# Layer with convolution, gated linear attention and product-key expert feed-forward

A Trainium2 kernel in raw Bass, and a series of changes to it. Each change is traced through the code, then its result is given.

The kernel takes 544 tokens, stored feature-major, through an input projection, a convolution branch beside four gated-linear-attention heads, an output projection with a norm, and a product-key expert layer with a second norm. Sync DMA streams weight tiles into `wraw`, the scalar engine rounds them to `wh`, GpSimd forms the remainder `wl`, and the tensor engine multiplies with these float32r parts. For the experts the vector engine picks 16 keys per head and writes one-hot matrices, the tensor engine turns them into gate matrices per token, and the scalar engine evicts these into two staging buffers `gst` and stores 17 chunks to DRAM, beside the hidden activations stored from `hb`. The sync engine later loads them back by group as `gt` and `hg`, the vector engine multiplies them, the tensor engine multiplies the results with the `v_t` weight tiles, and the vector engine adds those products into `acc`. Each engine runs its own stream, SBUF regions are reused at fixed offsets, and hand-counted semaphores order everything.

## The inputs

The reference program's inputs, by name, type and shape:

~~~text
x_prompt: float32 [1, 512, 2048]
x_sample: float32 [1, 32, 2048]
state_conv: float32 [1, 1, 30, 1024]
state_gla: float32 [1, 1, 4, 128, 256]
w_in: float32 [1, 2048, 5136]
conv_w: float32 [1, 31, 1024]
conv_b: float32 [1, 1024]
conv_ln_g: float32 [1, 1024]
conv_ln_b: float32 [1, 1024]
gla_gate_w: float32 [1, 16, 512]
gla_gate_b: float32 [1, 512]
gla_norm_g: float32 [1, 1024]
w_out: float32 [1, 2048, 2048]
ln1_g: float32 [1, 2048]
ln1_b: float32 [1, 2048]
peer_w_query: float32 [1, 2048, 2048]
peer_sub_keys: float32 [1, 8, 2, 128, 128]
peer_u: float32 [1, 16384, 2048]
peer_v: float32 [1, 16384, 2048]
ln2_g: float32 [1, 2048]
ln2_b: float32 [1, 2048]
~~~

## The kernel

This version passes the check below. Parts that the changes do not touch are left out, as marked.

~~~python
from contextlib import ExitStack
import numpy as np
import concourse.bass as bass
from concourse import mybir
from concourse.alu_op_type import AluOpType as ALU
F32 = mybir.dt.float32
F32R = mybir.dt.float32r
BF16 = mybir.dt.bfloat16
U32 = mybir.dt.uint32
I32 = mybir.dt.int32
ACT = mybir.ActivationFunctionType
AX = mybir.AxisListType.X
P = 128
TP, TS = 512, 32
T = TP + TS
TH = T // 2
D = 2048
KT = D // P
CONV, CW = 1024, 31
CT = CONV // P
NPAD = CW - 1
EXT = NPAD + TP + NPAD + TS
YL = EXT - NPAD
HEADS, DK, DV, RANK = 4, 128, 256, 16
TAU = 16.0
CH = 64
NC = TP // CH
PH, NKEY, TOPK = 8, 128, 16
TT = 5
EG = 8
NG = NKEY // EG
GC = 32
NGC = T // GC
EPS = 1e-5
ALPHA = 2.0 ** 0.25
AHEAD = 2
LEVELS = (32, 16, 8, 4, 2, 1)
class Counts:
    def __init__(self, eng):
        self.eng, self.base, self.loops = eng, {}, []
    def value(self, sem):
        v = self.base.get(sem.name, 0)
        for reg, per in self.loops:
            if per.get(sem.name, 0):
                v = reg * per[sem.name] + v
        return v
    def inc(self, ins, sem):
        ins.then_inc(sem, 1)
        self.base[sem.name] = self.base.get(sem.name, 0) + 1
    def done(self, ins, sem):
        self.inc(ins, sem)
        self.eng.wait_ge(sem, self.value(sem))
    def lag(self, ins, sem):
        self.inc(ins, sem)
        self.eng.wait_ge(sem, self.value(sem) - 1)
    def loop(self, n, per):
        return _Loop(self, n, per)
class _Loop:
    def __init__(self, c, n, per):
        self.c, self.n, self.per = c, n, {s.name: k for s, k in per.items()}
    def __enter__(self):
        self.fori = self.c.eng.Fori(0, self.n)
        reg = self.fori.__enter__()
        self.before = dict(self.c.base)
        self.c.loops.append((reg, self.per))
        return reg
    def __exit__(self, *e):
        self.c.loops.pop()
        if e[0] is None:
            for name in set(self.c.base) | set(self.per):
                got = self.c.base.get(name, 0) - self.before.get(name, 0)
                assert got == self.per.get(name, 0), (name, got, self.per.get(name, 0))
                self.c.base[name] = self.before.get(name, 0) + self.n * got
        return self.fori.__exit__(*e)
def program(nc, xT, w_in, w_f, w_out, w_q, u_t, v_t, conv_state, conv_w, conv_vec, gla_state,
# ... lines 76 to 78 left out
    with ctx:
        lo0 = -(-nc.sbuf_base // 32) * 32
        def at(name, shape, dt, off):
            return nc.alloc_sbuf_tensor_at(name, shape, dt, offset=lo0 + off)
        def sem(name):
            return ctx.enter_context(nc.semaphore(name))
        ROW = T * 4
# ... lines 86 to 88 left out
        TILE = KT * P * 4
# ... lines 90 to 126 left out
        hf = at("hf", [P, CT, T], F32, M1 + CT * ROW)
        E0 = M0 + CT * ROW
        ext = at("ext", [P, 2, EXT], F32, E0)
        csum1 = at("csum1", [P, T], F32, E0 + 2 * EXT * 4)
        csum2 = at("csum2", [P, T], F32, E0 + 2 * EXT * 4 + ROW)
        E1 = E0 + 2 * EXT * 4 + 2 * ROW
        cst = at("cst", [P, CT, NPAD], F32, E1)
        cpo = at("cpo", [P, 2, CT, NPAD], F32, E1 + CT * NPAD * 4)
        assert E1 + 3 * CT * NPAD * 4 <= M0 + 14 * ROW
        yb = [at("yb0", [P, YL], F32, S0 + 6016), at("yb1", [P, YL], F32, S0 + 8320)]
        yfb = at("yfb", [P, 2, T], F32, S0 + 10624)
        csq = at("csq", [P, 2, T], F32, M1 + 14 * ROW)
        yf = at("yf", [P, CT, T], F32, M1)
        sum1 = at("sum1", [P, T], F32, S0 + 9344)
        sum2 = at("sum2", [P, T], F32, S0 + 11520)
        sq = at("sq", [P, T], F32, S0 + 13696)
        tmp = [at(f"tmp{u}", [P, T], F32, S0 + 15872 + u * ROW) for u in range(2)]
        x2t = [at(f"x2t{u}", [P, T], F32, S0 + u * ROW) for u in range(4)]
        SC = 4
        qT = at("qT", [P, 2, T], F32, M0)
        skT = at("skT", [P, 2 * PH, P], F32, M0 + 2 * ROW)
        o = M1
        sc = at("sc", [P, SC, TT, P], F32, o); o += SC * TT * P * 4
        scw = at("scw", [P, TT, P], F32, o); o += TT * P * 4
        cand = at("cand", [P, TT, 256], F32, o); o += TT * 1024
        candw = at("candw", [P, TT, 256], F32, o); o += TT * 1024
        oh = at("oh", [P, TT, 16, 16], F32, o); o += TT * 1024
        sv = at("sv", [P, 2, TT, 16], F32, o); o += 640
        si = at("si", [P, 2, TT, 16], U32, o); o += 640
        sif = at("sif", [P, 2, TT, 16], F32, o); o += 640
        bs = at("bs", [P, TT, 16], F32, o); o += 320
        pos = at("pos", [P, TT, 16], U32, o); o += 320
        pab = at("pab", [P, 2, TT, 16], U32, o); o += 640
        pabf = at("pabf", [P, 2, TT, 16], F32, o); o += 640
        assert o <= M1 + KT * ROW, o - M1
        picks = at("picks", [P, 3, TT, PH, 16], F32, S0)
        gsum = at("gsum", [P, TT * PH], F32, S0 + 7680)
        picksT = at("picksT", [P, 3, T], F32, S0 + 7840)
        gate_p = [at(f"gate_p{a}", [P, T], F32, S0 + 14368 + a * ROW) for a in range(3)]
        hb = at("hb", [P, 2, 2, T], F32, M0)
        OH = 2 * 4 * P * 2
        gst = [at("gst0", [P, P, GC], F32, M0 + 4 * ROW), at("gst1", [P, P, GC], F32, M1 + 4 * OH)]
        part = at("part", [P, T], BF16, M1 + 4 * OH + P * GC * 4)
        oneA = [at(f"oneA{a}", [P, 2, 4, P], BF16, M1 + a * OH) for a in range(3)]
        oneB = at("oneB", [P, 2, 4, P], BF16, M1 + 3 * OH)
        Wh = [at(f"Wh{v}", [P, EG, T], F32R, X0 + v * KT * ROW) for v in range(2)]
        Wl = [at(f"Wl{v}", [P, EG, T], F32R, X0 + v * KT * ROW + EG * ROW) for v in range(2)]
        acc = at("acc", [P, KT, T], F32, M1)
        gt = at("gt", [P, NGC, EG, GC], F32, S0)
        hg = at("hg", [P, EG, T], F32, M0 + 4 * ROW)
        wt = [at(f"wt{v}", [P, T], F32, S0 + EG * ROW + v * ROW) for v in range(2)]
        fsum1 = at("fsum1", [P, T], F32, M0)
        fsum2 = at("fsum2", [P, T], F32, M0 + ROW)
        fsq = [at(f"fsq{u}", [P, T], F32, M0 + (2 + u) * ROW) for u in range(2)]
        ps = ctx.enter_context(nc.psum_tensor("ps", [P, 8, 512], F32))
        x_in = [sem(f"x_in{i}") for i in range(4)]
        consts_in, wf_in, keys_in = sem("consts_in"), sem("wf_in"), sem("sub_keys_in")
# ... lines 184 to 201 left out
            sem("conv_silu"), sem("mix_hi"), sem("head_mix_ready"),
            sem("conv_mix_ready"))
        yf_in = [sem("conv_back0"), sem("conv_back1")]
        r_s, rsq_s, rsq_u, rst_s, rmean_mm, x2n_s, x2a_s, x2h_s, x2_s, sc_set = (
            sem("residual_ready"), sem("residual_square"), sem("residual_square_used"), sem("norm1_sums"),
            sem("norm1_mean_mm"), sem("x2_normed"), sem("x2_scaled"), sem("x2_hi"), sem("x2_ready"),
            sem("score_pad_set"))
        inv_s, root_s = sem("inverse_variance"), sem("inverse_deviation")
        q_out, s_mm, s_out, topk_s, gd_s, ge_s, picks_s, pt_mm, pt_out = (
            sem("q_out"), sem("key_scores"), sem("key_scores_out"), sem("head_picked"), sem("gate_diff"),
            sem("gate_exp"), sem("picks_ready"), sem("picks_turned"), sem("picks_turned_out"))
        oneh, g_mm, g_out = sem("one_hots"), sem("g_mm"), sem("g_out")
        g_st, h_st = [sem("g_stored0"), sem("g_stored1")], [sem("h_stored0"), sem("h_stored1")]
        g_in, h_in = sem("g_group_in"), sem("h_group_in")
        h_out, w_s, y_add, acc_set = sem("gelu_out"), sem("w_ready"), sem("y_added"), sem("acc_set")
        wp_s, wh_s = sem("w_product"), sem("w_hi")
        n2_sq, n2_used, n2_st, n2_mm, n2_dve, n2_pool, n2_out, y_st = (
            sem("norm2_square"), sem("norm2_square_used"), sem("norm2_sums"), sem("norm2_mean_mm"),
            sem("norm2_by_dve"), sem("norm2_by_pool"), sem("norm2_out"), sem("y_stored"))
        POOL_K = range(2, KT, 3)
        NZ, NCV, NO, NQ = 6 * HEADS, 2 * CT, KT, 2 * PH
        A_OUT, A_Q, A_U = NZ + NCV, NZ + NCV + NO, NZ + NCV + NO + NQ
        BLK = 10
        assert BLK * HEADS == A_OUT and 2 * HEADS == CT
        A_V = A_U + NKEY
        U_A, U_B = 4, NGC
        U_C = NKEY // 4 - U_A - U_B
        halves = [slice(h * TH, (h + 1) * TH) for h in range(2)]
        e_state, e_sample = NPAD + TP, NPAD + TP + NPAD
        def n_conv(c):
            return BLK * (c // 2) + 2 * (c % 2)
        def n_head(h, j):
            return BLK * h + 4 + j
        chunks = [(c, c * CH, CH) for c in range(NC)] + [(NC, TP, TS)]
        def parts(a):
            return a.rearrange("p (h t) -> p h t", h=2)
        def zr(u):
            return ps[:, 2 * u:2 * u + 2, 0:TH]
        def yr(u):
            return ps[:, 4 + 2 * u:6 + 2 * u, 0:TH]
        def f(ap):
            return ap.bitcast(F32)
        block = ctx.enter_context(nc.Block())
        @block.sync
        def _(sp):
            def load(dst, src, s):
                sp.dma_start(dst, src).then_inc(s, 16)
            def tile(src, u):
                load(wraw[:, u], src, w_in_s[u])
            def pairs(w):
                return w.rearrange("(n u) p k c -> n u p k c", u=2)
# ... lines 253 to 257 left out
            tile(pairs(w_in)[0, 1], 1)
            for dst, src in ((ident, ident_in), (iota, iota_in), (cvec, conv_vec), (gb, gate_b), (ng, norm_g),
                             (lvec, ln_vec), (masks, masks_in), (gw, gate_w), (cwt, conv_w)):
                load(dst[:], src, consts_in)
            def stream(src, n0, i0, i1):
                s = pairs(src)
                with sp.Fori(0, i1 - i0) as i:
                    for u in range(2):
                        sp.wait_ge(wlo, i * 2 + (n0 + u - 1))
                        tile(s[bass.ds(i + i0, 1), u].rearrange("o p k c -> (o p) k c"), u)
            stream(w_in, 2, 1, (NZ + NCV) // 2)
            stream(w_out, A_OUT, 0, NO // 2)
            s = pairs(w_q)
            for u in range(2):
                sp.wait_ge(wlo, A_Q + u - 1)
                tile(s[0, u], u)
            sp.wait_ge(mm, A_Q)
            load(skT[:], sub_keys, keys_in)
            stream(w_q, A_Q + 2, 1, NQ // 2)
# ... lines 277 to 279 left out
            vs = v_t.rearrange("(g n u) p k c -> g n u p k c", u=2, n=EG // 2)
            def group_in(g):
                for dst, src, q in ((gt[:].rearrange("p c e t -> p c (e t)"), gsrc, g_in),
                                    (hg[:].rearrange("p (n u) t -> p n (u t)", u=2), hsrc, h_in)):
                    a = src[g] if isinstance(g, int) else src[bass.ds(g, 1)].rearrange("o p n q -> (o p) n q")
                    load(dst, a, q)
            def v_pairs(g, i0, i1):
                with sp.Fori(i0, i1) as i:
                    for u in range(2):
                        sp.wait_ge(wlo, (g * EG + (A_V - 1 + u)) + i * 2)
                        t = vs[bass.ds(g, 1), bass.ds(i, 1), u]
                        tile(t.rearrange("o q p k c -> (o q p) k c"), u)
            for v in range(2):
                sp.wait_ge(g_st[v], 16 * (NGC // 2 + 1))
            for v in range(2):
                sp.wait_ge(h_st[v], 16 * (EG // 4))
            group_in(0)
            with sp.Fori(0, NG - 1) as g:
                v_pairs(g, 0, EG // 4)
                sp.wait_ge(w_s, g * EG + EG)
                for v in range(2):
                    sp.wait_ge(h_st[v], 16 * (NKEY // 4))
                group_in(g + 1)
                v_pairs(g, EG // 4, EG // 2)
            with sp.Fori(NG - 1, NG) as g:
                v_pairs(g, 0, EG // 2)
            for k in range(0, KT, 2):
                sp.wait_ge(n2_out, k + 2)
                sp.dma_start(y_out[:, k:k + 2], acc[:, k:k + 2]).then_inc(y_st, 16)
            sp.wait_ge(y_st, 16 * (KT // 2))
        @block.gpsimd
        def _(pool):
            nc.gpsimd.memset(ones[:], 1.0).then_inc(ones_set, 1)
            def lo(n, u, freed):
                pool.wait_ge(whi, n + 1)
                if freed is not None:
                    pool.wait_ge(mm, freed)
                nc.gpsimd.tensor_tensor(wl[:, u], wraw[:, u], f(wh[:, u]), ALU.subtract).then_inc(wlo, 1)
            for u in range(2):
                lo(u, u, None)
            def lo_pairs(i0, i1):
                with pool.Fori(i0, i1) as i:
                    for u in range(2):
                        lo(i * 2 + u, u, i * 2 + (u - 1))
            lo_pairs(1, A_OUT // 2 + 1)
            for c in range(CT):
                pool.wait_ge(mixh_s, c + 3)
                nc.gpsimd.tensor_tensor(ml[:, c], yf[:, c], f(mh[:, c]), ALU.subtract).then_inc(mixc_s, 1)
            lo_pairs(A_OUT // 2 + 1, A_Q // 2 + 1)
            for k in range(KT):
                pool.wait_ge(x2h_s, k + 1)
                nc.gpsimd.tensor_tensor(xl[:, k], x2t[k % 4][:], f(xh[:, k]), ALU.subtract).then_inc(x2_s, 1)
            lo_pairs(A_Q // 2 + 1, A_V // 2 + 1)
            with pool.Fori(1, NKEY // 2) as i:
# ... lines 334 to 336 left out
            for i, k in enumerate(POOL_K):
                nc.gpsimd.tensor_tensor(acc[:, k], acc[:, k], fsum1[:], ALU.subtract).then_inc(n2_pool, 1)
                pool.wait_ge(n2_pool, 2 * i + 1)
                nc.gpsimd.tensor_tensor(acc[:, k], acc[:, k], fsum2[:], ALU.mult).then_inc(n2_pool, 1)
        @block.tensor
        def _(pe):
            mat = nc.tensor.matmul
            def job(u, n, ah, al, out, waits, first_k=None, ks=range(KT), begin=True, end=True):
                if begin:
                    pe.wait_ge(wlo, n + 1)
# ... lines 347 to 367 left out
            def mean_mm(s1, s2, b, wait, value, done):
                pe.wait_ge(wait, value)
                for j, s in enumerate((s1, s2)):
                    for i in range(2):
                        ins = mat(ps[:, b + 2 * j + i, 0:TH], ones[:], s[:, halves[i]], start=True, stop=True)
                ins.then_inc(done, 1)
            def conv_waits(c, gate):
                if c % 2:
                    return [(sg_s if gate else glu_s, c)]
                return [(z_out, 3 * c if gate else 3 * c - 1)] if c else []
            def conv_piece(h, i):
                if h + 1 == HEADS:
                    return
                c, gate, q = 2 * h + 2 + i // 8, i // 4 % 2, i % 4
                job(gate, n_conv(c) + gate, xh, xl, zr(gate), conv_waits(c, gate),
                    ks=range(4 * q, 4 * q + 4), begin=(q == 0), end=(q == 3))
            def gla(h):
# ... lines 385 to 443 left out
                pe.wait_ge(p_out, 2 * h + 1)
                mat(ps[:, 4, 0:DV], kdN[0:TS, NC], vN[0:TS, NC], start=True, stop=True).then_inc(p_mm, 1)
                conv_piece(h, 12)
                pe.wait_ge(qb_s, h + 1)
# ... lines 448 to 474 left out
            def w_out_k(k):
                if k >= CT:
                    pe.wait_ge(mix_s, 1 + (k >= 12))
                else:
                    pe.wait_ge(mixc_s, k + 1)
            for u in range(2):
                job(u, A_OUT + u, mh, ml, zr(u), [(stat_s, 1)], w_out_k, ks=range(CT, KT), end=False)
            for k in range(CT):
                for u in range(2):
                    job(u, A_OUT + u, mh, ml, zr(u), [], w_out_k, ks=range(k, k + 1), begin=False, end=(k == CT - 1))
            with pe.Fori(1, NO // 2) as i:
                for u in range(2):
                    job(u, i * 2 + (A_OUT + u), mh, ml, zr(u), [(r_s, i * 2 + (u - 1))])
            mean_mm(sum1, sum2, 4, rst_s, 1, rmean_mm)
            def x2_k(k):
                pe.wait_ge(x2_s, k + 1)
            def q_job(u, n):
                job(u, n + A_Q, xh, xl, zr(u), [(q_out, n - 1)])
            def key_scores(u, n):
                pe.wait_ge(q_out, n + 1)
                if not (isinstance(n, int) and n < 2):
                    pe.wait_ge(s_out, n - 1)
                for tt in range(TT):
                    m = P if tt < 4 else TS
                    o_ps = ps[0:m, 4 + 2 * u, tt * P:tt * P + P] if tt < 4 else ps[0:m, 5 + 2 * u, 0:P]
                    key = skT[:, n] if isinstance(n, int) else skT[:, bass.ds(n, 1)].rearrange("p o c -> p (o c)")
                    ins = mat(o_ps, qT[:, u, tt * P:tt * P + m], key, start=True, stop=True)
                ins.then_inc(s_mm, 1)
            for k in range(KT):
# ... lines 504 to 507 left out
            key_scores(0, 0)
            with pe.Fori(1, NQ // 2) as i:
                q_job(0, i * 2)
                key_scores(1, i * 2 - 1)
                q_job(1, i * 2 + 1)
                key_scores(0, i * 2)
            key_scores(1, NQ - 1)
            def u_tile(n, u):
                job(u, n + A_U, xh, xl, zr(u), [(h_out, n + 1)])
            def g_group(q, v, bank):
                pe.wait_ge(oneh, q + 1)
                pe.wait_ge(g_out, q + 1)
                for t in range(4):
                    o_ps = ps[:, bank, t * P:(t + 1) * P]
                    for a in range(3):
                        ins = mat(o_ps, oneB[:, v, t], oneA[a][:, v, t], start=(a == 0), stop=(a == 2))
                ins.then_inc(g_mm, 1)
            pe.wait_ge(q_out, NQ)
            with pe.Fori(0, U_A) as i:
                for w in range(4):
                    u_tile(i * 4 + w, w % 2)
            pe.wait_ge(picks_s, 1)
            pe.wait_ge(s_out, NQ)
            for a in range(3):
                for tt in range(TT):
                    m = P if tt < 4 else TS
                    src = picks[0:m, a, tt].rearrange("p h k -> p (h k)")
                    col = a * 4 * P + tt * P
                    dst = ps[:, 4 + a, tt * P:tt * P + m] if tt < 4 else ps[:, 7, a * TS:a * TS + m]
                    ins = nc.tensor.transpose(dst, src, ident[0:m, 0:m])
            ins.then_inc(pt_mm, 1)
            pe.wait_ge(pt_out, 1)
            with pe.Fori(0, U_B) as i:
                for w in range(4):
                    u_tile(i * 4 + (4 * U_A + w), w % 2)
                    for q in range(2):
                        g_group(i * 8 + (2 * w + q), q, 4 + (2 * w + q) % 4)
            with pe.Fori(0, U_C) as i:
                for w in range(4):
                    u_tile(i * 4 + (4 * (U_A + U_B) + w), w % 2)
            def v_products(v, u, d, e):
                for w, m in ((wh, Wh[v]), (wh, Wl[v]), (wl, Wh[v])):
                    for h in range(2):
                        ins = mat(yr(d)[:, h], w[:, u, d * EG + e], m[:, e, halves[h]],
                                  start=(e == 0 and w is wh and m is Wh[v]), stop=(e == EG - 1 and w is wl))
                return ins
            def v_tile(g, v, i, u):
                pe.wait_ge(wlo, (g * EG + (A_V + u + 1)) + i * 2)
                pe.wait_ge(w_s, g * EG + EG)
                for d in range(2):
                    pe.wait_ge(y_add, g * KT + (i * 4 + (2 * u + d + 1)))
                    for e in range(EG):
                        ins = v_products(v, u, d, e)
                    ins.then_inc(mm, 1)
            def v_group(g, v, i0=0):
                with pe.Fori(i0, EG // 2) as i:
                    for u in range(2):
                        v_tile(g, v, i, u)
# ... lines 566 to 576 left out
            v_group(1, 1)
            with pe.Fori(1, NG // 2) as g:
                for v in range(2):
                    v_group(g * 2 + v, v)
            mean_mm(fsum1, fsum2, 4, n2_st, 1, n2_mm)
        @block.scalar
        def _(a):
            C = Counts(a)
            go = nc.scalar.activation
            def hi(n, u, freed):
                a.wait_ge(w_in_s[u], n * 8 + (16 - 8 * u))
                if freed is not None:
                    a.wait_ge(mm, freed)
                go(wh[:, u], wraw[:, u], ACT.Copy).then_inc(whi, 1)
            a.sem_inc(g_out, 4)
            a.sem_inc(h_out, AHEAD)
            a.sem_inc(g_st[1], 16)
            for i in range(4):
                a.wait_ge(x_in[i], 16)
                go(xh[:, 4 * i:4 * i + 4], x_raw[:, 4 * i:4 * i + 4], ACT.Copy).then_inc(x_hi, 1)
            hi(0, 0, None)
            hi(1, 1, None)
            a.wait_ge(f_mm, 1)
            go(parts(flr[:]), ps[0:RANK, 4:6, 0:TH], ACT.Copy).then_inc(f_out, 1)
            a.wait_ge(consts_in, 16 * 9)
            def root(buf, n):
                a.wait_ge(inv_s, n + 1)
                go(buf[:], buf[:], ACT.Sqrt).then_inc(root_s, 1)
            def gla_state_in(h):
                a.dma_start(state[:, 0], gla_state[:, h]).then_inc(gs_in, 16)
# ... lines 607 to 609 left out
            def conv_value(c):
                n = n_conv(c)
                a.wait_ge(mm, n + 1)
                hi(n + 2, 0, None)
            def conv_gate(c):
                n, e = n_conv(c) + 1, c % 2
                a.wait_ge(mm, n + 1)
                if c >= 2:
                    a.wait_ge(yf_s, c - 1)
                go(ext[:, e, NPAD:NPAD + TH], ps[:, 2, 0:TH], ACT.Sigmoid)
                go(ext[:, e, NPAD + TH:e_state], ps[:, 3, 0:TP - TH], ACT.Sigmoid)
                go(ext[:, e, e_sample:EXT], ps[:, 3, TP - TH:TH], ACT.Sigmoid).then_inc(sg_s, 1)
                hi(n + 2, 1, None)
            def conv_square(c):
                a.wait_ge(yf_s, c + 1)
                a.dma_start(yf_dram[c], yfb[:, c % 2]).then_inc(yf_st, 16)
                go(csq[:, c % 2], yfb[:, c % 2], ACT.Square).then_inc(csq_s, 1)
# ... lines 627 to 680 left out
            for h in range(HEADS):
                for j in range(6):
# ... lines 683 to 686 left out
                    go(parts(z[:, j]), zr(j % 2), ACT.Silu if j >= 4 else ACT.Copy,
                       scale=DK ** -0.5 if j == 0 else 1.0).then_inc(z_out, 1)
                    hi(n + 2, j % 2, n + 1)
                    if j == 3:
# ... lines 691 to 727 left out
            def q_evict(u, n, hi_next):
                a.wait_ge(mm, n + (A_Q + 1))
                if not (isinstance(n, int) and n < 2):
                    a.wait_ge(s_mm, n - 1)
                go(parts(qT[:, u]), zr(u), ACT.Copy).then_inc(q_out, 1)
                if hi_next:
                    hi(n + (A_Q + 2), u, None)
            def score_evict(n, slot, first=False):
                a.wait_ge(s_mm, n + 1)
                if not first:
                    a.wait_ge(topk_s, n - (SC - 1))
                go(sc[:, slot, 0:4].rearrange("p q k -> p (q k)"), ps[:, 4 + 2 * (slot % 2), :], ACT.Copy)
                go(sc[0:TS, slot, 4], ps[0:TS, 5 + 2 * (slot % 2), 0:P], ACT.Copy).then_inc(s_out, 1)
            for n in range(SC):
                q_evict(n % 2, n, True)
                if n:
                    score_evict(n - 1, n - 1, True)
            with a.Fori(1, NQ // SC) as i:
                for j in range(SC):
                    q_evict(j % 2, i * SC + j, True)
                    score_evict(i * SC + (j - 1), (j - 1) % SC)
            score_evict(NQ - 1, SC - 1)
            def u_tile(n, w, first):
                a.wait_ge(mm, n + (A_U + 1))
                if w % 2 == 0 and not first:
                    a.wait_ge(h_st[w // 2], (n - w) * 4)
                C.done(go(parts(hb[:, w // 2, w % 2]), zr(w % 2), ACT.Gelu), h_out)
                hi(n + (A_U + 2), w % 2, None)
            def h_store(i, w):
                d = h_dram[bass.ds(i * 2 + w // 2, 1)] if not isinstance(i, int) else h_dram[2 * i + w // 2:2 * i + w // 2 + 1]
                a.dma_start(d.rearrange("o p u t -> (o p) u t"), hb[:, w // 2]).then_inc(h_st[w // 2], 16)
            def u_four(i, first=False):
                for w in range(4):
                    u_tile(i * 4 + w, w, first)
                    if w % 2:
                        h_store(i, w)
            C.base[h_out.name] = AHEAD
            u_four(0, True)
            with C.loop(U_A - 2, {h_out: 4}) as i:
                u_four(i + 1)
            a.wait_ge(gd_s, 1)
            go(picks[:, 0], picks[:, 0], ACT.Exp).then_inc(ge_s, 1)
            u_four(U_A - 1)
            a.wait_ge(pt_mm, 1)
            for j in range(3):
                go(picksT[:, j, 0:TP], ps[:, 4 + j, :], ACT.Copy)
            go(picksT[:, :, TP:T], ps[:, 7, 0:3 * TS].rearrange("p (a t) -> p a t", a=3), ACT.Copy).then_inc(pt_out, 1)
            def g_evict(c, b, q, stored):
                a.wait_ge(g_mm, c * 8 + (q + 1 + AHEAD))
                if q == 0 and stored is not None:
                    a.wait_ge(g_st[b], stored)
                C.done(go(gst[b][:, :, 4 * q:4 * q + 4].rearrange("p i t -> p t i"),
                          ps[:, 4 + q % 4, :].rearrange("p (t i) -> p t i", t=4), ACT.Copy), g_out)
            def u_and_g(c, b, stored=None):
                for w in range(4):
                    u_tile((c + U_A) * 4 + w, w, False)
                    if w % 2:
                        h_store(c + U_A, w)
                    for q in range(2):
                        g_evict(c, b, 2 * w + q, stored)
                d = g_dram[bass.ds(c, 1)].rearrange("o j i t -> (o j) i t") if not isinstance(c, int) else g_dram[c]
                a.dma_start(d, gst[b][:]).then_inc(g_st[b], 16)
            C.base[g_out.name] = 4
            u_and_g(0, 0)
            assert U_B % 2 == 1
            with C.loop(U_B // 2, {h_out: 8, g_out: 16}) as i:
                for b in (1, 0):
                    u_and_g(i * 2 + (2 - b), b, i * 16 + 16)
            with C.loop(U_C, {h_out: 4}) as i:
                u_four(i + (U_A + U_B))
            for e in range(EG):
                a.wait_ge(wp_s, e + 1)
                go(Wh[0][:, e], wt[e % 2][:], ACT.Copy).then_inc(wh_s, 1)
            with a.Fori(0, (NG - 1) * EG // 2) as i:
                for u in range(2):
                    hi(i * 2 + (A_V + u + 2), u, i * 4 + (A_V + 2 * u + 2))
            for m in range(EG):
                n = (NG - 1) * EG + m
                if m + 2 < EG:
                    hi(A_V + n + 2, m % 2, A_V + 2 * n + 2)
# ... lines 808 to 811 left out
                    go(fsq[k % 2][:], acc[:, k], ACT.Square).then_inc(n2_sq, 1)
            root(fsum2, HEADS + 2)
            for k in range(KT):
                if k in POOL_K:
                    a.wait_ge(n2_pool, 2 * POOL_K.index(k) + 2)
                else:
                    a.wait_ge(n2_dve, k + 1 - len([j for j in POOL_K if j < k]))
                go(acc[:, k], acc[:, k], ACT.Identity, scale=lvec[:, 2, k:k + 1],
                   bias=lvec[:, 3, k:k + 1]).then_inc(n2_out, 1)
            a.wait_ge(y_st, 16 * (KT // 2))
            a.wait_ge(st_out, 32 * HEADS)
            a.wait_ge(cst_out, 32)
            for v in range(2):
                a.wait_ge(g_st[v], 16 * (NGC // 2 + 1))
            for v in range(2):
                a.wait_ge(h_st[v], 16 * (NKEY // 4))
        @block.vector
        def _(v_):
            C = Counts(v_)
            tt_, ts_, stt_, cp = (nc.vector.tensor_tensor, nc.vector.tensor_scalar,
                                  nc.vector.scalar_tensor_tensor, nc.vector.tensor_copy)
            def one(ap):
                return ap.rearrange("p o t -> p (o t)")
            v_.sem_inc(y_add, AHEAD)
            C.base[y_add.name] = AHEAD
            v_.sem_inc(rsq_u, 1)
            C.base[rsq_u.name] = 1
            for i in range(4):
                s = slice(4 * i, 4 * i + 4)
                v_.wait_ge(x_hi, i + 1)
                C.inc(tt_(xl[:, s], x_raw[:, s], f(xh[:, s]), ALU.subtract), x_lo)
            v_.wait_ge(x_lo, 4)
            v_.wait_ge(f_mm, 1)
# ... lines 845 to 849 left out
            def blocks(ap, l):
                m = LEVELS[l]
                n = (TP if m == CH // 2 else T) // (2 * m)
                return ap[:, 0:n * 2 * m].rearrange("p (n two m) -> p n two m", two=2, m=m), n, m
            def gla(h):
                q, k = z[:, 0], z[:, 1]
                v_.wait_ge(gz_ra, h + 1)
                C.done(ts_(parts(bcum[:]), yr(0), gb[:, h:h + 1], 0.0, ALU.add, ALU.min), gz_rd)
                for e in range(2):
                    v_.wait_ge(csq_s, 2 * h + e + 1)
                    C.done(tt_(csum2[:], csum2[:], csq[:, e], ALU.add), dve)
                if h == HEADS - 1:
                    v_.sem_inc(cst_s, 1)
                v_.wait_ge(soft, h + 1)
                C.done(tt_(ke[0][:], bcum[:], qe[0][:], ALU.subtract), dve)
                C.done(nc.vector.tensor_tensor_scan(bcum[:], keep[:], ke[0][:], 0.0, ALU.mult, ALU.add), dve)
                def distances(l):
                    b, n, m = blocks(bcum, l)
                    d, _, _ = blocks(dist[l % 2], l)
                    mid = b[:, :, 0, m - 1:m].to_broadcast([P, n, m])
                    tt_(d[:, :, 0], mid, b[:, :, 0], ALU.subtract)
                    C.done(tt_(d[:, :, 1], b[:, :, 1], mid, ALU.subtract), dist_s)
# ... lines 872 to 936 left out
            def glu(c):
                e = c % 2
                v_.wait_ge(mm, n_conv(c) + 1)
                v_.wait_ge(sg_s, c + 1)
                for r, src in ((slice(NPAD, NPAD + TH), ps[:, 0, 0:TH]),
                               (slice(NPAD + TH, e_state), ps[:, 1, 0:TP - TH])):
                    tt_(ext[:, e, r], src, ext[:, e, r], ALU.mult)
                r = slice(e_sample, EXT)
                C.done(tt_(ext[:, e, r], ps[:, 1, TP - TH:TH], ext[:, e, r], ALU.mult), glu_s)
# ... lines 946 to 964 left out
            def norm_stats(n, s1, s2, t, sums):
                C.done(ts_(parts(s1[:]), sums(0), 1.0 / n, None, ALU.mult), dve)
                C.done(tt_(t[:], s1[:], s1[:], ALU.mult), dve)
                C.done(stt_(parts(s2[:]), sums(1), 1.0 / n, parts(t[:]), ALU.mult, ALU.subtract), dve)
                C.done(ts_(s2[:], s2[:], 0.0, EPS, ALU.max, ALU.add), dve)
                C.done(nc.vector.reciprocal(s2[:], s2[:]), inv_s)
                v_.wait_ge(root_s, C.base[inv_s.name])
# ... lines 972 to 1019 left out
            LOWEST = -3.0e38
# ... lines 1021 to 1034 left out
            for h in range(PH):
                for p in range(2):
                    v_.wait_ge(s_out, 2 * h + p + 1)
                    top16(sc[:, (2 * h + p) % SC], scw, sv[:, p], si[:, p], topk_s)
                C.done(cp(sif[:], si[:]), dve)
                s4 = [P, TT, 16, 16]
                C.done(tt_(cand[:].rearrange("p t (a b) -> p t a b", a=16),
                           sv[:, 0].unsqueeze(3).to_broadcast(s4), sv[:, 1].unsqueeze(2).to_broadcast(s4), ALU.add), dve)
                top16(cand, candw, bs, pos, dve)
                cp(picks[:, 0, :, h], bs[:])
                ts_(pab[:, 0], pos[:], 4, None, ALU.logical_shift_right)
                C.done(ts_(pab[:, 1], pos[:], 15, None, ALU.bitwise_and), dve)
                C.done(cp(pabf[:], pab[:]), dve)
                flat = [P, TT * 16, 16]
                oh3 = oh[:].rearrange("p t k a -> p (t k) a")
                for p in range(2):
                    at_ = pabf[:, p].rearrange("p t k -> p (t k)").unsqueeze(2).to_broadcast(flat)
                    C.done(tt_(oh3, at_, iota[:, 0:16].unsqueeze(1).to_broadcast(flat), ALU.is_equal), dve)
                    C.done(tt_(oh[:], oh[:], sif[:, p].unsqueeze(2).to_broadcast(s4), ALU.mult), dve)
                    C.done(nc.vector.tensor_reduce(picks[:, 1 + p, :, h], oh[:], AX, ALU.add), dve)
            g2 = picks[:, 0].rearrange("p t h k -> p (t h) k")
            C.done(cp(gsum[:], g2[:, :, 0]), dve)
            gs_b = gsum[:].unsqueeze(2).to_broadcast([P, TT * PH, 16])
            C.done(tt_(g2, g2, gs_b, ALU.subtract), gd_s)
            v_.wait_ge(ge_s, 1)
            C.done(nc.vector.tensor_reduce(gsum[:], g2, AX, ALU.add), dve)
            C.done(nc.vector.reciprocal(gsum[:], gsum[:]), dve)
            C.done(tt_(g2, g2, gs_b, ALU.mult), picks_s)
            v_.wait_ge(pt_out, 1)
            for a in range(2):
                C.done(cp(part[:], picksT[:, 0]), dve)
                C.done(cp(gate_p[a][:], part[:]), dve)
                out = gate_p[2][:] if a else picksT[:, 0]
                C.done(tt_(out, picksT[:, 0], gate_p[a][:], ALU.subtract), dve)
            with C.loop(T // 8, {oneh: 2}) as i:
                for u in range(2):
                    v_.wait_ge(g_mm, i * 2 + (u + 1))
                    for t in range(4):
                        tok = bass.ds(i * 8 + (4 * u + t), 1)
                        for a in range(3):
                            ts_(oneA[a][:, u, t], iota[:], picksT[:, 1, tok], gate_p[a][:, tok], ALU.is_equal, ALU.mult)
                        ins = ts_(oneB[:, u, t], iota[:], picksT[:, 2, tok], None, ALU.is_equal)
                    C.inc(ins, oneh)
            v_.wait_ge(g_mm, T // 4 + AHEAD)
            v_.wait_ge(g_st[1], 16 * (NGC // 2 + 1))
            with C.loop(KT, {dve: 2}) as k:
                kk = bass.ds(k, 1)
                C.done(ts_(one(acc[:, kk]), one(f(xh[:, kk])), ALPHA, None, ALU.mult), dve)
                C.done(stt_(one(acc[:, kk]), one(f(xl[:, kk])), ALPHA, one(acc[:, kk]), ALU.mult, ALU.add), dve)
            v_.sem_inc(acc_set, 1)
            def make_w(g, v, es):
                for j, e in enumerate(es):
                    v_.wait_ge(g_in, g * 16 + 16)
                    v_.wait_ge(h_in, g * 16 + 16)
                    gate = gt[:, :, e].rearrange("p c o t -> p c (o t)")
                    hh = one(hg[:, e]).rearrange("p (c t) -> p c t", c=NGC)
                    C.lag(tt_(wt[j][:].rearrange("p (c t) -> p c t", c=NGC), hh, gate, ALU.mult), dve)
                for j, e in enumerate(es):
                    C.lag(cp(one(Wh[v][:, e]), wt[j][:]), dve)
                v_.wait_ge(dve, C.value(dve))
                for j, e in enumerate(es):
                    C.inc(tt_(one(Wl[v][:, e]), wt[j][:], one(f(Wh[v][:, e])), ALU.subtract), w_s)
                v_.wait_ge(w_s, C.value(w_s))
            def add_y(g, i, u):
                for d in range(2):
                    v_.wait_ge(mm, (g * KT + (A_V + 2 * u + d + 1)) + i * 4)
                    dd = bass.ds(i * 4 + (2 * u + d), 1)
                    a_ = parts(one(acc[:, dd]))
                    C.done(tt_(a_, a_, yr(d), ALU.add), y_add)
# ... lines 1104 to 1106 left out
            def w_lo(e):
                v_.wait_ge(wh_s, e + 1)
                C.inc(tt_(Wl[0][:, e], wt[e % 2][:], f(Wh[0][:, e]), ALU.subtract), w_s)
            for e in range(EG):
                if e >= 2:
                    v_.wait_ge(w_s, e - 1)
                C.inc(tt_(wt[e % 2][:].rearrange("p (c t) -> p c t", c=NGC),
                          hg[:, e].rearrange("p (c t) -> p c t", c=NGC), gt[:, :, e], ALU.mult), wp_s)
                if e:
                    w_lo(e - 1)
            w_lo(EG - 1)
            v_.wait_ge(w_s, EG)
            def v_group(g, v):
                with C.loop(EG // 4, {y_add: 4}) as i:
                    for u in range(2):
                        add_y(g, i, u)
                with C.loop(EG // 4, {y_add: 4, dve: 8, w_s: 4}) as i:
                    for u in range(2):
                        make_w(g + 1, 1 - v, [bass.ds(i * 4 + (2 * u + j), 1) for j in range(2)])
                        add_y(g, i + EG // 4, u)
# ... lines 1127 to 1146 left out
def _tiles(w, cols):
    n = w.shape[1] // cols
    return np.ascontiguousarray(w.reshape(-1, P, n, cols).transpose(2, 1, 0, 3))
def _by_feature(a):
    return np.ascontiguousarray(a.T.reshape(-1, P, a.shape[0]).transpose(1, 0, 2))
def _level_masks():
    s, t = np.arange(CH)[:, None], np.arange(CH)[None, :]
    m = [((s // l) % 2 == 0) & (t // l == s // l + 1) for l in LEVELS] + [s == t]
    return np.ascontiguousarray(np.stack(m, 1).astype(np.float32))
def kernel(x_prompt, x_sample, state_conv, state_gla, w_in, conv_w, conv_b, conv_ln_g, conv_ln_b,
# ... lines 1157 to 1161 left out
    QK, V = HEADS * DK, HEADS * DV
# ... lines 1163 to 1170 left out
    def vec(a):
        return np.asarray(a)[0].reshape(-1, P).T
# ... lines 1173 to 1198 left out
    args = [nc.dram_tensor("in_" + n, a.shape, F32, kind="ExternalInput").ap() for n, a in ins.items()]
    args += [nc.dram_tensor("out_" + n, s, F32, kind="ExternalOutput").ap() for n, s in outs.items()]
    args.append(nc.dram_tensor("g_scratch", (NGC, P, P, GC), F32, kind="Internal").ap())
    args.append(nc.dram_tensor("h_scratch", (NKEY // 2, P, 2, T), F32, kind="Internal").ap())
    args.append(nc.dram_tensor("conv_scratch", (CT, P, T), F32, kind="Internal").ap())
# ... lines 1204 to 1206 left out
    def rows(a):
        return np.ascontiguousarray(np.asarray(a).transpose(2, 1, 0).reshape(1, 1, NPAD, CONV))
    def states(a):
        return np.ascontiguousarray(np.asarray(a).transpose(1, 0, 2))[None, None]
# ... lines 1211 to 1213 left out
~~~

## The check

Each version is built for the chip and then run in the instruction-level simulator with its race detector on. The run must end, and the outputs must be finite and agree with the reference within bounds. A version can fail by a data race (a PSUM bank conflict among them), a semaphore race, a deadlock, NaN or inf, wrong values, a read of memory that it has not written, or a refusal by the build. The simulator fills memory that was never written with NaN and refuses most reads of bytes that still belong to an earlier tile.

## Change 1, to the kernel above

~~~diff
--- before.py
+++ after.py
@@ -162,13 +162,14 @@
         picks = at("picks", [P, 3, TT, PH, 16], F32, S0)
         gsum = at("gsum", [P, TT * PH], F32, S0 + 7680)
         picksT = at("picksT", [P, 3, T], F32, S0 + 7840)
-        gate_p = [at(f"gate_p{a}", [P, T], F32, S0 + 14368 + a * ROW) for a in range(3)]
+        gate_h = at("gate_h", [P, T], F32R, S0 + 14368)
+        gate_l = at("gate_l", [P, T], F32R, S0 + 14368 + ROW)
         hb = at("hb", [P, 2, 2, T], F32, M0)
-        OH = 2 * 4 * P * 2
-        gst = [at("gst0", [P, P, GC], F32, M0 + 4 * ROW), at("gst1", [P, P, GC], F32, M1 + 4 * OH)]
-        part = at("part", [P, T], BF16, M1 + 4 * OH + P * GC * 4)
-        oneA = [at(f"oneA{a}", [P, 2, 4, P], BF16, M1 + a * OH) for a in range(3)]
-        oneB = at("oneB", [P, 2, 4, P], BF16, M1 + 3 * OH)
+        OH = 2 * 4 * P * 4
+        gst = [at("gst0", [P, P, GC], F32, M0 + 4 * ROW), at("gst1", [P, P, GC], F32, M1 + 3 * OH)]
+        oneAh = at("oneAh", [P, 2, 4, P], F32R, M1)
+        oneAl = at("oneAl", [P, 2, 4, P], F32R, M1 + OH)
+        oneB = at("oneB", [P, 2, 4, P], F32R, M1 + 2 * OH)
         Wh = [at(f"Wh{v}", [P, EG, T], F32R, X0 + v * KT * ROW) for v in range(2)]
         Wl = [at(f"Wl{v}", [P, EG, T], F32R, X0 + v * KT * ROW + EG * ROW) for v in range(2)]
         acc = at("acc", [P, KT, T], F32, M1)
@@ -519,8 +520,8 @@
                 pe.wait_ge(g_out, q + 1)
                 for t in range(4):
                     o_ps = ps[:, bank, t * P:(t + 1) * P]
-                    for a in range(3):
-                        ins = mat(o_ps, oneB[:, v, t], oneA[a][:, v, t], start=(a == 0), stop=(a == 2))
+                    mat(o_ps, oneB[:, v, t], oneAh[:, v, t], start=True, stop=False)
+                    ins = mat(o_ps, oneB[:, v, t], oneAl[:, v, t], start=False, stop=True)
                 ins.then_inc(g_mm, 1)
             pe.wait_ge(q_out, NQ)
             with pe.Fori(0, U_A) as i:
@@ -1061,18 +1062,15 @@
             C.done(nc.vector.reciprocal(gsum[:], gsum[:]), dve)
             C.done(tt_(g2, g2, gs_b, ALU.mult), picks_s)
             v_.wait_ge(pt_out, 1)
-            for a in range(2):
-                C.done(cp(part[:], picksT[:, 0]), dve)
-                C.done(cp(gate_p[a][:], part[:]), dve)
-                out = gate_p[2][:] if a else picksT[:, 0]
-                C.done(tt_(out, picksT[:, 0], gate_p[a][:], ALU.subtract), dve)
+            C.done(cp(gate_h[:], picksT[:, 0]), dve)
+            C.done(tt_(gate_l[:], picksT[:, 0], f(gate_h[:]), ALU.subtract), dve)
             with C.loop(T // 8, {oneh: 2}) as i:
                 for u in range(2):
                     v_.wait_ge(g_mm, i * 2 + (u + 1))
                     for t in range(4):
                         tok = bass.ds(i * 8 + (4 * u + t), 1)
-                        for a in range(3):
-                            ts_(oneA[a][:, u, t], iota[:], picksT[:, 1, tok], gate_p[a][:, tok], ALU.is_equal, ALU.mult)
+                        ts_(oneAh[:, u, t], iota[:], picksT[:, 1, tok], f(gate_h[:, tok]), ALU.is_equal, ALU.mult)
+                        ts_(oneAl[:, u, t], iota[:], picksT[:, 1, tok], f(gate_l[:, tok]), ALU.is_equal, ALU.mult)
                         ins = ts_(oneB[:, u, t], iota[:], picksT[:, 2, tok], None, ALU.is_equal)
                     C.inc(ins, oneh)
             v_.wait_ge(g_mm, T // 4 + AHEAD)
~~~

The change replaces the three-part bfloat16 split of the gate with a two-part float32r split, stores the one-hots as float32r, and moves `gst1` within the `M1` region. Two things are to be checked: whether `gate_h` and `gate_l` together carry the gate accurately enough through the two matmuls in `g_group`, and whether `oneAh`, `oneAl`, `oneB` and `gst1` occupy disjoint bytes clear of live data.

`cp(gate_h[:], picksT[:, 0])` writes the float32r part, and the next line writes `gate_l` from `picksT[:, 0]` minus `f(gate_h[:])`; `C.done` waits after each. `oneB` holds only 0 and 1, so the two matmuls, `start=True` then `start=False`, add both parts and drop no product. What is lost is at most a rounding of `gate_l`, second order in float32r, no more than the order of the `wl` by `Wl` term that `v_products` leaves out.

`OH` is 2*4*128*4 = 4096 bytes. `oneAh`, `oneAl` and `oneB` start at 0, 4096 and 8192 in `M1`, and `gst1` takes 12288 to 28672, so the four are disjoint.

The earlier tenants there, `sc` to `sv`, serve the picking loop, which the vector engine ends before its first one-hot. The first write into `gst1`, chunk 1, waits for `g_mm` at 8 + 1 + 2 = 11, behind those one-hots. Ahead of `acc` stand the waits for `g_mm` at 138 and `g_st[1]` at 144, the initial 16 plus eight odd chunks. All bytes are free when reused.

Verdict: it passes the check.

Result: the version passed the check.

## Change 2, on top of change 1

~~~diff
--- before.py
+++ after.py
@@ -5,7 +5,6 @@
 from concourse.alu_op_type import AluOpType as ALU
 F32 = mybir.dt.float32
 F32R = mybir.dt.float32r
-BF16 = mybir.dt.bfloat16
 U32 = mybir.dt.uint32
 I32 = mybir.dt.int32
 ACT = mybir.ActivationFunctionType
@@ -1074,7 +1073,6 @@
                         ins = ts_(oneB[:, u, t], iota[:], picksT[:, 2, tok], None, ALU.is_equal)
                     C.inc(ins, oneh)
             v_.wait_ge(g_mm, T // 4 + AHEAD)
-            v_.wait_ge(g_st[1], 16 * (NGC // 2 + 1))
             with C.loop(KT, {dve: 2}) as k:
                 kk = bass.ds(k, 1)
                 C.done(ts_(one(acc[:, kk]), one(f(xh[:, kk])), ALPHA, None, ALU.mult), dve)
~~~

The change deletes the `BF16` alias and the vector engine's wait on `g_st[1]` ahead of the loop that fills `acc`. Two things are to be checked: whether every matmul read of `oneAh`, `oneAl` and `oneB` is ordered before the first write of `acc`, and whether the last store out of `gst[1]` is ordered before the writes of `acc` that cover its bytes.

`g_group` increments `g_mm` on its last matmul. `g_evict` counts group n as done at n + 1 + `AHEAD`, so the 136 groups end at 138, the value in `v_.wait_ge(g_mm, T // 4 + AHEAD)`. Matmuls complete in program order, as the Trainium skill states under "PSUM — Partial Sum Buffer". Every read of `oneAh`, `oneAl` and `oneB` therefore precedes `acc`.

`gst1` lies at `M1` + 12288 to 28672. `acc` starts at `M1` in slices of 2176 bytes, so slices 5 to 13 share bytes with it. The last chunk in `gst[1]` is 15, filled after the scalar engine sees `g_st[1]` at 7*16 + 16 = 128; its store raises the count to 144.

Group 135 needs `g_out` at 136, which is the initial 4 plus 132 evictions. By then the store of chunk 15 has been issued, after eviction 127, but nothing on the way through `g_out` and `g_mm` to the vector engine waits for 144. The `ts_` on slice 5 writes `acc` unordered against the DMA that may still be reading `gst[1]`, which is a data race.

Verdict: it fails with a data race.

Result: the version failed with a data race.

~~~text
RaceCondition: Single-core race (core 0)
WRITE(acc_134) without proper synchronization with prior op READ(gst1_126) that updates g_stored1 to 144, but this WRITE only waited on g_stored1 >= 128. The prior op is SDMA packets on HWDGE queue of Activation (qActDynamicHW) engines 0,1,2,3,4,5,6,7,8,9,10,11,12,13,14,15 (#80 on engine 0).
Prior Instruction I-9703 : ACT DMACopy out=[dt.float32@g_scratch_set:R[Activation_tmp_9701][[4096, 128], [1, 4096]], R64[Activation_bcreg1_lo:Activation_bcreg1_hi]] in=[dt.float32@gst1_126_set:[[4096, 128], [1, 4096]], R64[Activation_bcreg1_lo:Activation_bcreg1_hi]] queue=qActDynamicHW mode=Copy oob_is_err=True cce_op=AluOpType.bypass single_packet=False ant_dge_precooked=True  update:S[g_stored1]+=16
[cut]
~~~

## Change 3, to the kernel above

~~~diff
--- before.py
+++ after.py
@@ -1076,7 +1076,6 @@
                         ins = ts_(oneB[:, u, t], iota[:], picksT[:, 2, tok], None, ALU.is_equal)
                     C.inc(ins, oneh)
             v_.wait_ge(g_mm, T // 4 + AHEAD)
-            v_.wait_ge(g_st[1], 16 * (NGC // 2 + 1))
             with C.loop(KT, {dve: 2}) as k:
                 kk = bass.ds(k, 1)
                 C.done(ts_(one(acc[:, kk]), one(f(xh[:, kk])), ALPHA, None, ALU.mult), dve)
~~~

The change deletes the vector engine's wait on `g_st[1]` between its wait on `g_mm` and the loop that fills `acc`. Two things are to be checked: whether the DMA that reads `gst[1]` last is known to have finished before `acc` is written over those bytes, and whether the `g_mm` wait covers every matmul that reads `oneA` and `oneB`.

`OH` is 2*4*128*2 = 2048 bytes, which puts `gst1` at `M1` + 8192 to 24576. `acc` starts at `M1` in slices of 2176 bytes, so slices 3 to 11 cover it. `gst[1]` holds the odd chunks; the last, chunk 15, is filled after `g_st[1]` reaches 128, and its store raises that to 144. The remaining waits for 144 stand in the sync stream before `group_in(0)` and at the end of the scalar stream, and neither holds the vector engine here. The Trainium skill, "DMA: Bandwidth & Descriptors", states that only the full increment means a transfer is done.

The `g_mm` wait is for 136 + 2 = 138, the last of 136 groups, each counted on its final matmul, so the reads of `oneA` and `oneB` are covered. About stores it shows little: group 135 needs 132 evictions, and the store of chunk 15 is issued after eviction 127, so it is known to be issued only. The `ts_` that writes `acc` slice 3 races with the DMA's read of `gst[1]`.

Verdict: it fails with a data race.

Result: the version failed with a data race.

~~~text
RaceCondition: Single-core race (core 0)
WRITE(acc_137) without proper synchronization with prior op READ(gst1_127) that updates g_stored1 to 144, but this WRITE only waited on g_stored1 >= 128. The prior op is SDMA packets on HWDGE queue of Activation (qActDynamicHW) engines 0,1,2,3,4,5,6,7,8,9,10,11,12,13,14,15 (#80 on engine 0).
Prior Instruction I-9738 : ACT DMACopy out=[dt.float32@g_scratch_set:R[Activation_tmp_9736][[4096, 128], [1, 4096]], R64[Activation_bcreg1_lo:Activation_bcreg1_hi]] in=[dt.float32@gst1_127_set:[[4096, 128], [1, 4096]], R64[Activation_bcreg1_lo:Activation_bcreg1_hi]] queue=qActDynamicHW mode=Copy oob_is_err=True cce_op=AluOpType.bypass single_packet=False ant_dge_precooked=True  update:S[g_stored1]+=16
[cut]
~~~

## Change 4, on top of change 1

~~~diff
--- before.py
+++ after.py
@@ -165,8 +165,8 @@
         gate_h = at("gate_h", [P, T], F32R, S0 + 14368)
         gate_l = at("gate_l", [P, T], F32R, S0 + 14368 + ROW)
         hb = at("hb", [P, 2, 2, T], F32, M0)
+        gst = at("gst", [P, P, GC], F32, M0 + 4 * ROW)
         OH = 2 * 4 * P * 4
-        gst = [at("gst0", [P, P, GC], F32, M0 + 4 * ROW), at("gst1", [P, P, GC], F32, M1 + 3 * OH)]
         oneAh = at("oneAh", [P, 2, 4, P], F32R, M1)
         oneAl = at("oneAl", [P, 2, 4, P], F32R, M1 + OH)
         oneB = at("oneB", [P, 2, 4, P], F32R, M1 + 2 * OH)
@@ -212,7 +212,7 @@
             sem("q_out"), sem("key_scores"), sem("key_scores_out"), sem("head_picked"), sem("gate_diff"),
             sem("gate_exp"), sem("picks_ready"), sem("picks_turned"), sem("picks_turned_out"))
         oneh, g_mm, g_out = sem("one_hots"), sem("g_mm"), sem("g_out")
-        g_st, h_st = [sem("g_stored0"), sem("g_stored1")], [sem("h_stored0"), sem("h_stored1")]
+        g_st, h_st = sem("g_stored"), [sem("h_stored0"), sem("h_stored1")]
         g_in, h_in = sem("g_group_in"), sem("h_group_in")
         h_out, w_s, y_add, acc_set = sem("gelu_out"), sem("w_ready"), sem("y_added"), sem("acc_set")
         wp_s, wh_s = sem("w_product"), sem("w_hi")
@@ -290,8 +290,7 @@
                         sp.wait_ge(wlo, (g * EG + (A_V - 1 + u)) + i * 2)
                         t = vs[bass.ds(g, 1), bass.ds(i, 1), u]
                         tile(t.rearrange("o q p k c -> (o q p) k c"), u)
-            for v in range(2):
-                sp.wait_ge(g_st[v], 16 * (NGC // 2 + 1))
+            sp.wait_ge(g_st, 16 * NGC)
             for v in range(2):
                 sp.wait_ge(h_st[v], 16 * (EG // 4))
             group_in(0)
@@ -591,7 +590,6 @@
                 go(wh[:, u], wraw[:, u], ACT.Copy).then_inc(whi, 1)
             a.sem_inc(g_out, 4)
             a.sem_inc(h_out, AHEAD)
-            a.sem_inc(g_st[1], 16)
             for i in range(4):
                 a.wait_ge(x_in[i], 16)
                 go(xh[:, 4 * i:4 * i + 4], x_raw[:, 4 * i:4 * i + 4], ACT.Copy).then_inc(x_hi, 1)
@@ -773,27 +771,25 @@
             for j in range(3):
                 go(picksT[:, j, 0:TP], ps[:, 4 + j, :], ACT.Copy)
             go(picksT[:, :, TP:T], ps[:, 7, 0:3 * TS].rearrange("p (a t) -> p a t", a=3), ACT.Copy).then_inc(pt_out, 1)
-            def g_evict(c, b, q, stored):
+            def g_evict(c, q, first):
                 a.wait_ge(g_mm, c * 8 + (q + 1 + AHEAD))
-                if q == 0 and stored is not None:
-                    a.wait_ge(g_st[b], stored)
-                C.done(go(gst[b][:, :, 4 * q:4 * q + 4].rearrange("p i t -> p t i"),
+                if q == 0 and not first:
+                    a.wait_ge(g_st, c * 16)
+                C.done(go(gst[:, :, 4 * q:4 * q + 4].rearrange("p i t -> p t i"),
                           ps[:, 4 + q % 4, :].rearrange("p (t i) -> p t i", t=4), ACT.Copy), g_out)
-            def u_and_g(c, b, stored=None):
+            def u_and_g(c, first=False):
                 for w in range(4):
                     u_tile((c + U_A) * 4 + w, w, False)
                     if w % 2:
                         h_store(c + U_A, w)
                     for q in range(2):
-                        g_evict(c, b, 2 * w + q, stored)
+                        g_evict(c, 2 * w + q, first)
                 d = g_dram[bass.ds(c, 1)].rearrange("o j i t -> (o j) i t") if not isinstance(c, int) else g_dram[c]
-                a.dma_start(d, gst[b][:]).then_inc(g_st[b], 16)
+                a.dma_start(d, gst[:]).then_inc(g_st, 16)
             C.base[g_out.name] = 4
-            u_and_g(0, 0)
-            assert U_B % 2 == 1
-            with C.loop(U_B // 2, {h_out: 8, g_out: 16}) as i:
-                for b in (1, 0):
-                    u_and_g(i * 2 + (2 - b), b, i * 16 + 16)
+            u_and_g(0, True)
+            with C.loop(U_B - 1, {h_out: 4, g_out: 8}) as i:
+                u_and_g(i + 1)
             with C.loop(U_C, {h_out: 4}) as i:
                 u_four(i + (U_A + U_B))
             for e in range(EG):
@@ -822,8 +818,7 @@
             a.wait_ge(y_st, 16 * (KT // 2))
             a.wait_ge(st_out, 32 * HEADS)
             a.wait_ge(cst_out, 32)
-            for v in range(2):
-                a.wait_ge(g_st[v], 16 * (NGC // 2 + 1))
+            a.wait_ge(g_st, 16 * NGC)
             for v in range(2):
                 a.wait_ge(h_st[v], 16 * (NKEY // 4))
         @block.vector
@@ -1074,7 +1069,6 @@
                         ins = ts_(oneB[:, u, t], iota[:], picksT[:, 2, tok], None, ALU.is_equal)
                     C.inc(ins, oneh)
             v_.wait_ge(g_mm, T // 4 + AHEAD)
-            v_.wait_ge(g_st[1], 16 * (NGC // 2 + 1))
             with C.loop(KT, {dve: 2}) as k:
                 kk = bass.ds(k, 1)
                 C.done(ts_(one(acc[:, kk]), one(f(xh[:, kk])), ALPHA, None, ALU.mult), dve)
~~~

The change keeps one `gst` buffer in `M0` with one semaphore `g_st`, rewrites the scalar engine's chunk loop to match, and drops the vector engine's `g_st` wait before `acc`. Two things are to be checked: whether `g_evict` writes a chunk into `gst` only after the previous chunk's store has completed, and whether `acc` shares no bytes with a buffer that a store may still be reading.

Chunk 0 is evicted with `first` true, and 16 trips of `u_and_g(i + 1)` evict chunks 1 to 16. For chunk c, `a.wait_ge(g_st, c * 16)` stands at q = 0 ahead of the first write. `g_st` starts at 0 and each store adds 16, so 16c means that stores 0 to c - 1 are complete. The Trainium skill, "DMA: Bandwidth & Descriptors", warns of two transfers in flight sharing a semaphore; here store c is issued after that wait, so at most one store that counts on `g_st` is in flight. `C.done` on each eviction fills the buffer before its store, and a trip adds 4 to `h_out` and 8 to `g_out`, as declared.

`gst` takes `M0` + 8704 to 25088, inside the bytes of `hg`, which run to 26112. `v_group` reads `hg` in `make_w` while `add_y` updates `acc`, so the layout keeps those bytes apart from `acc` at `M1`. Under `acc` lie the one-hots, covered by `g_mm` at 138. `hg` is loaded over `gst` only after `sp.wait_ge(g_st, 16 * NGC)`, 272 for 17 stores.

Verdict: it passes the check.

Result: the version passed the check.
